# A change to a kernel

A Trainium2 kernel in Tile. Each change is traced through the code before it is run; then its result is given, and at the end why.

## The inputs

From the reference program:

~~~python
D_MODEL = 1024
BATCH = 1
SEQ = 256
DEPTH = 2
CHUNK = 64
N_A_LAYERS = DEPTH // 2
N_B_LAYERS = DEPTH - N_A_LAYERS
A_HEADS = 8
A_KEY_DIM = 128
A_VAL_DIM = D_MODEL // A_HEADS
A_FORGET_DIM = A_HEADS * A_KEY_DIM
A_IN_DIM = 2 * A_FORGET_DIM + 2 * D_MODEL
B_HEADS = 16
B_HEAD_DIM = D_MODEL // B_HEADS
B_DIM = B_HEADS * B_HEAD_DIM
B_PAST_CHUNKS = 8
B_BAND = (B_PAST_CHUNKS + 1) * CHUNK
REL_CLIP = 256
N_REL = REL_CLIP + CHUNK
FFN_DIM = -(-8 * D_MODEL // (3 * 256)) * 256
NORM_EPS = 1e-6
N_MOD = 6
MASK_VALUE = -1e30
MIN_FORGET = 1e-30
DEPTH_2 = 1
MEM_LEN = 256
EPS = 1e-6
HEAD_DIM = 64
ATTN_WIDTH = D_MODEL // 2
ATTN_Q_HEADS = ATTN_WIDTH // HEAD_DIM
ATTN_KV_HEADS = 2
ATTN_REP = ATTN_Q_HEADS // ATTN_KV_HEADS
KV_WIDTH = ATTN_KV_HEADS * HEAD_DIM
WINDOW = 128
ATTN_BLOCK = 128
SGU_WIDTH = D_MODEL - ATTN_WIDTH
SGU_GROUP_DIM = 64
SGU_GROUPS = SGU_WIDTH // SGU_GROUP_DIM
SGU_CHUNK = 128
IN_WIDTH = ATTN_WIDTH + 2 * KV_WIDTH + 2 * SGU_WIDTH
X_HEADS = 4
def setup_inputs(seed=0):
    out = dict(first_inputs(seed))
    for name, value in second_inputs(seed + 1).items():
        if name != "x":
            out[name + "_2"] = value
    return out
def setup_inputs(seed=0):
    import zlib
    import numpy as np
    out = dict(_drawn_inputs(seed))
    spreads = {}
    factors = {'norm_mix': 2.833,
     'a_out_norm': 3.177,
     'kv_norm': 8.0,
     'q_norm_2': 2.971,
     'attn_sinks_2': 3.686,
     'sgu_norm_2': 5.084,
     'norm_cross_2': 8.0,
     'norm_mem_2': 6.437,
     'cq_norm_2': 8.0,
     'ck_norm_2': 8.0,
     'norm_ffn_2': 8.0}
    for name, (base, spread) in spreads.items():
        noise = np.random.default_rng([zlib.crc32(name.encode()), seed]).standard_normal(out[name].shape)
        drawn = base * np.exp(spread * noise) if base else spread * noise
        out[name] = __import__('jax').numpy.asarray(drawn.astype(out[name].dtype))
    for name, factor in factors.items():
        out[name] = (out[name] * factor).astype(out[name].dtype)
    return out
~~~

## The kernel

This version passes the check below. Parts that the changes do not touch are left out, as marked.

~~~python
from collections import deque
from contextlib import ExitStack
from functools import partial
from itertools import chain, islice
import numpy as np
import concourse.bass as bass
import concourse.tile as tile
from concourse import mybir
from concourse.bass import ds
from concourse.masks import make_identity
F32 = mybir.dt.float32
F32R = mybir.dt.float32r
BF16 = mybir.dt.bfloat16
I32 = mybir.dt.int32
# ... lines 15 to 17 left out
AX = mybir.AxisListType
PSUM = bass.MemoryType.PSUM
DRAM = bass.MemoryType.DRAM
P = 128
D = 1024
T = 256
KC = D // P
# ... lines 25 to 27 left out
NE = 32
# ... lines 29 to 51 left out
COLS = {}
# ... lines 53 to 66 left out
def shape_constants():
# ... lines 68 to 70 left out
    for lv in LEVELS:
# ... lines 72 to 75 left out
        masks.append(np.tile(m, (4, 1)))
# ... lines 77 to 79 left out
    before = i < j
# ... lines 81 to 93 left out
def _build(ctx, tc, nc, A, out, dbg):
    cp = ctx.enter_context(tc.tile_pool(name="const", bufs=1))
    gs = ctx.enter_context(tc.tile_pool(name="stats", bufs=1))
    wp = ctx.enter_context(tc.tile_pool(name="weights", bufs=6))
    pa = ctx.enter_context(tc.tile_pool(name="acc", bufs=1, space=PSUM))
# ... lines 99 to 102 left out
    dense = ctx.enter_context(ExitStack())
    gp = dense.enter_context(tc.tile_pool(name="dense", bufs=1))
    side = ctx.enter_context(ExitStack())
    sp = side.enter_context(tc.tile_pool(name="side", bufs=1, side="right"))
# ... lines 107 to 110 left out
    crow = sp.tile([P, D], F32, tag="mt", name="crow", bufs=2)[0:1]
    nc.sync.dma_start(crow, A["rows"][:, ROWS["c"][0]:ROWS["c"][0] + D])
# ... lines 113 to 118 left out
    ones = cp.tile([P, P], F32, name="ones")
    nc.gpsimd.memset(ones, 1.0)
# ... lines 121 to 145 left out
    tp_ = [gp]
    def uid(s):
        ctr[0] += 1
        return f"{s}{ctr[0]}"
    wcount = [0]
    slots = [wp]
# ... lines 152 to 172 left out
    def split(raw, w=512, keep=lambda i: i):
        hi = gp.tile([P, w], F32R, tag="whi", name=uid("whi"), bufs=4)
        lo = gp.tile([P, w], F32R, tag="wlo", name=uid("wlo"), bufs=4)
        keep(nc.scalar.activation(hi, raw, AF.Copy))
        keep(nc.vector.tensor_sub(lo, raw, hi.bitcast(F32)))
        return hi, lo
    def mm3(o, lh, ll, rh, rl, first, last):
        nc.tensor.matmul(o, lh, rh, start=first, stop=False, skip_group_check=True)
        nc.tensor.matmul(o, lh, rl, start=False, stop=False, skip_group_check=True)
        nc.tensor.matmul(o, ll, rh, start=False, stop=last, skip_group_check=True)
    ring = deque(range(4))
    def acc_bank(shape):
        ring.rotate(-1)
        return pa.tile(shape, F32, tag=f"acc{ring[-1]}", name=uid("acc"))
# ... lines 187 to 232 left out
    def gemm_t(w, u, n=512, pool=None, ks=range(KC)):
        ps = [bank(pool) for _ in range(n // 256)]
        for _ in steps_t(w, u, ps, n, ks):
            pass
        return ps
    def flat2(pool=None):
        return [bank(pool).rearrange("p a b -> p (a b)") for _ in range(2)]
    def gemm_n(w, u, n=512, pool=None):
        ps = flat2(pool)
        for _ in steps_n(w, u, ps, n):
            pass
        return ps
    def small(tag, w=32, dt=F32, bufs=4):
        return gs.tile([P, w], dt, tag=tag, name=uid(tag), bufs=bufs)
# ... lines 247 to 257 left out
    def squares(src, n=512):
        sq = tp_[0].tile([P, n], F32, tag="sq", name=uid("sq"), bufs=2)
        nc.scalar.activation(sq, src, AF.Square)
        return sq
    def sum_squares(src, scale=None, pool=pm, tag="mm"):
        ss = pool.tile([P, T], F32, tag=tag, name=uid("ss"))
        for kk in range(4):
            sq = tp_[0].tile([P, 2, T], F32, tag="sq", name=uid("sq"), bufs=2)
            if scale is None:
                nc.scalar.activation(sq, src(kk), AF.Square)
            else:
                for k2 in range(2):
                    nc.scalar.activation(sq[:, k2, :], src(kk)[:, k2, :], AF.Square, scale=scale(2 * kk + k2))
            for k2 in range(2):
                nc.tensor.matmul(ss, ones, sq[:, k2, :], start=kk == 0 and k2 == 0, stop=kk == 3 and k2 == 1)
        return ss
    def new_u(pool=None):
        pool = pool or gp
        return (pool.tile([P, KC, T], F32R, tag="uh", name=uid("uh")),
                pool.tile([P, KC, T], F32R, tag="ul", name=uid("ul")))
    def put_u(u, k, src, gain, r, shift=None, keep=lambda i: i):
# ... lines 279 to 281 left out
        if shift is None:
            nc.scalar.activation(hi, t, AF.Copy)
# ... lines 284 to 287 left out
    def put_hl(hi, lo, src):
        nc.scalar.activation(hi, src, AF.Copy)
        nc.vector.tensor_sub(lo, src, hi.bitcast(F32))
    def hpair(kk):
        return h[:, 2 * kk:2 * kk + 2, :]
    table("silu_and_others")
    sqs = gp.tile([P, 2, T], F32, tag="sq", name="sqs", bufs=2)
    for kk in range(4):
        sq = gp.tile([P, 2, T], F32, tag="whi", name=uid("sq"), bufs=4) if kk else sqs
        nc.scalar.activation(sq, hpair(kk), AF.Square)
        if kk:
            nc.vector.tensor_add(sqs, sqs, sq)
    cb = sp.tile([P, D], F32, name="cb")
    for i in range(2):
        ps = bank(pa).rearrange("p a b -> p (a b)")
        nc.tensor.matmul(ps, ones[0:1, :], crow[:, i * 512:i * 512 + 512], start=True, stop=True)
        nc.scalar.activation(cb[:, i * 512:i * 512 + 512], ps, AF.Silu)
    modr = gp.tile([P, 14, 8], F32, name="modr")
    modc = gp.tile([P, 14, 8], F32, name="modc")
    def mod_row(w, g, j, keep=lambda i: i):
        keep(nc.vector.scalar_tensor_tensor(w, w, 1.0, cb, op0=ALU.mult, op1=ALU.mult, accum_out=modr[:, g, j:j + 1]))
    def mod_queue(g, gain=None):
        def one(j):
            w = sp.tile([P, D], F32, tag="mt", name=uid("mt"), bufs=2)
# ... lines 312 to 315 left out
        for j in range(8):
            rows_.append((g, partial(one, j)))
    def mod_need(g):
        while any(x == g for x, _ in rows_):
            rows_.popleft()[1]()
    def mod_bias(g):
        o, _ = COLS["modb"]
# ... lines 323 to 329 left out
    def residual(kk, ps, gate=None):
        if gate is None:
            nc.vector.tensor_add(hpair(kk), ps, hpair(kk))
        else:
            for k2 in range(2):
                k = 2 * kk + k2
                nc.vector.scalar_tensor_tensor(h[:, k, :], ps[:, k2, :], gate(k), h[:, k, :], op0=ALU.mult, op1=ALU.add)
# ... lines 337 to 343 left out
    def norm(outs):
        r = inv_rms(sum_squares(hpair), D)
# ... lines 346 to 349 left out
    memv_d = dp.tile([P, 2, D], F32, name="memv_d")
    um = (sp.tile([P, KC, T], F32R, name="umh"), sp.tile([P, KC, T], F32R, name="uml"))
    def mem_prepare():
        m = []
        for i in range(2):
            m.append(sp.tile([P, 4, T], F32, tag="mt", name=uid("mt"), bufs=2))
            nc.sync.dma_start(m[i], A["memT"][i * 512:i * 512 + 512].rearrange("(k p) t -> p k t", p=P))
        r = inv_rms(sum_squares(lambda kk: m[kk // 2][:, 2 * (kk % 2):2 * (kk % 2) + 2, :], None, pb, "bg"), D)
        for k in range(KC):
            late.append(partial(put_u, um, k, m[k // 4][:, k % 4, :], col("nmem", k), r))
# ... lines 360 to 363 left out
    def mem_k(hd):
        for _ in mem_k_steps(hd):
            pass
    def mem_k_steps(hd):
# ... lines 368 to 374 left out
        nc.scalar.activation(e, ps, AF.Copy)
        sq = squares(e)
        ss = pb.tile([P, T], F32, tag="bg", name=uid("ss"))
        for c in range(2):
            nc.tensor.matmul(ss, ones, sq[:, c * T:(c + 1) * T], start=c == 0, stop=c == 1)
# ... lines 380 to 383 left out
    def mem_v(c):
        for _ in mem_v_steps(c):
            pass
    def mem_v_steps(c, pool=pb):
# ... lines 388 to 394 left out
        nc.scalar.activation(e, ps, AF.Copy)
        nc.sync.dma_start(memv_d[:, :, c * 256:c * 256 + 256], e)
    fc = gp.tile([P, 3, 8], F32, name="fc")
# ... lines 398 to 403 left out
    for k2 in range(2):
        nc.tensor.matmul(ss, ones, sqs[:, k2, :], start=k2 == 0, stop=k2 == 1)
    r = inv_rms(ss, D)
    u = new_u()
    gb = gp.tile([P, 8], F32, name="gb")
# ... lines 409 to 412 left out
    fps = [[bank(pa) for _ in range(2)] for _ in range(2)]
# ... lines 414 to 418 left out
    def u_row(k):
        wm = wslot(D)
# ... lines 421 to 432 left out
        t = gp.tile([P, T], F32, tag="ut", name=uid("ut"), bufs=2)
# ... lines 434 to 440 left out
    def w_split(n):
        raw = ws[n // 4][:, 0, (2, 3, 0, 1)[n % 4] * 512:][:, :512]
        hi = gp.tile([P, 512], F32R, tag="whi", name=uid("whi"), bufs=4)
        lo = gp.tile([P, 512], F32R, tag="wlo", name=uid("wlo"), bufs=4)
        parts.append((hi, lo))
        keep(nc.scalar.activation(hi, raw, AF.Copy))
# ... lines 447 to 449 left out
    for _ in chain(islice(row_ := u_row(0), 3), w_split(0), row_, w_split(1), w_split(2)):
# ... lines 451 to 463 left out
    with tc.tile_pool(name="hgrn", bufs=1, reuse_waits="tile") as hp:
# ... lines 465 to 479 left out
        v = hp.tile([P, 2, D], F32, name="v")
        at = hp.tile([P, 8, 3, P], F32, name="at")
# ... lines 482 to 566 left out
        def v_steps(c):
            ps = flat2(pa)
            yield from steps_n(a_in(c), u, ps, whole=whole)
            for tt in range(2):
                nc.scalar.activation(v[:, tt, (c - 4) * 512:(c - 4) * 512 + 512], ps[tt], AF.Copy)
# ... lines 572 to 601 left out
        for _ in fill:
# ... lines 603 to 607 left out
        for hf in range(2):
            ss = small("oss", 8)
            pos = []
            for tt in range(2):
                po = acc_bank([P, 4, P]) if hf else pm.tile([P, 4, P], F32, tag="mm", name=uid("po"))
                pos.append(po)
# ... lines 614 to 619 left out
                for j in range(4):
                    sq = hp.tile([P, P], F32, tag="osq", name=uid("osq"), bufs=2)
                    nc.scalar.activation(sq, po[:, j, :], AF.Square, accum_out=ss[:, 4 * tt + j:4 * tt + j + 1])
            r = inv_rms(ss, P, 8, pool=gs)
            for tt in range(2):
# ... lines 625 to 633 left out
                nc.scalar.activation(oT[0][o], tp, AF.Copy, scale=col("aon"))
# ... lines 635 to 641 left out
    def ffn(layer, shift, scale, gate, filler):
# ... lines 643 to 646 left out
        with tc.tile_pool(name=f"ffn{layer}", bufs=2, reuse_waits="tile") as fp, \
                tc.tile_pool(name=f"fw{layer}", bufs=6, reuse_waits="tile") as fw:
            slots[:] = [fw] * 6 + [wp] * 6
            wcount[0] = 0
            acc = [bank(pa) for _ in range(4)]
            def second(bk, wo, hh, hl):
                for f2, half in ((0, 0), (1, 0), (0, 1), (1, 1)) if bk == 10 else ((0, 0), (0, 1), (1, 0), (1, 1)):
                        fc = bk * 2 + f2
                        hi, lo = split(wo[(bk % 2) * 2 + f2][:, half * 512:half * 512 + 512])
                        for j in range(4):
                            sl = slice(j * P, j * P + P)
                            mm3(acc[2 * half + j // 2][:, j % 2, :], hi[:, sl], lo[:, sl], hh[:, f2, :], hl[:, f2, :],
# ... lines 659 to 661 left out
            for bk in range(11):
                w = wtile([win[:, bk * 256:bk * 256 + 256], win[:, FFN + bk * 256:FFN + bk * 256 + 256]])
                if bk % 2 == 0:
                    nf = 4 if bk < 10 else 2
                    wo = wtile(wout[bk * 256:bk * 256 + nf * P, :], nf, D)
# ... lines 667 to 679 left out
            for kk in range(4):
                residual(kk, acc[kk], mcol(gate))
# ... lines 682 to 690 left out
    with tc.tile_pool(name="band", bufs=1, reuse_waits="tile") as bp:
        u = new_u()
        u1 = new_u(bp)
        r = inv_rms(sum_squares(hpair), D)
        for k in range(KC):
            put_u(u, k, h[:, k, :], mcol(13)(k), r, mcol(12)(k))
            pause(1 if k else 6)
            late.append(partial(put_u, u1, k, h[:, k, :], mcol(7)(k), r, mcol(6)(k)))
# ... lines 699 to 704 left out
        v = bp.tile([P, 2, D], F32, name="v1")
        nc.gpsimd.memset(qz[64:128, 0::2, :], 0.0)
        nc.gpsimd.memset(qz[0:64, 1::2, :], 0.0)
        def k_out(c, i, ps):
            nc.scalar.activation(kT[:, 4 * c + 2 * i:4 * c + 2 * i + 2, :], ps[i], AF.Copy)
        def v_out(c, tt, ps):
            nc.scalar.activation(v[:, tt, c * 512:c * 512 + 512], ps[tt], AF.Copy)
        def q_out(c, i, ps):
            h0 = 8 * c + 4 * i
            for e in range(2):
                rows = slice(64 * e, 64 * e + 64)
                nc.scalar.activation(qz[rows, h0 + e:h0 + 4:2, :], ps[i][rows], AF.Copy, scale=0.125)
        for c in range(2):
            ps = gemm_n(wtile(A["kv_w"][:, D + c * 512:D + c * 512 + 512]), u, pool=pa)
# ... lines 719 to 728 left out
        def pair(j):
            mx = small("mx", 16, bufs=4)
            ss_ = []
            for e in range(2):
# ... lines 733 to 740 left out
                for tt in range(2):
# ... lines 742 to 745 left out
                    ss_.append((s, nk))
# ... lines 747 to 755 left out
            for e in range(2):
# ... lines 757 to 765 left out
                else:
                    nc.scalar.activation(pT, ptp, AF.Copy)
# ... lines 768 to 774 left out
        wo, accs, outs, held = [], [], [], []
        def start_half(half):
            wo.append(wtile(A["b_w_o"][:, half * 512:half * 512 + 512]))
            accs.append([bank(pa) for _ in range(2)])
            outs.append(steps_t(wo[half], oT, accs[half]))
            if half == 0:
                held.extend([ring.pop(), ring.pop()])
            else:
                ring.extend(held)
        for step, ops in enumerate(FS):
            for _ in range(2):
# ... lines 786 to 797 left out
        for _ in memk:
            pass
        mod_need(8)
        for half in range(2):
            if len(outs) == half:
                start_half(half)
            for _ in outs[half]:
# ... lines 805 to 812 left out
    with tc.tile_pool(name="blk2", bufs=1, reuse_waits="tile") as bp:
# ... lines 814 to 818 left out
        r = inv_rms(sum_squares(hpair, lambda k: fc[:, 1, k:k + 1]), D, eps=1)
# ... lines 820 to 839 left out
        def q_out(i, ps):
            sq = squares(ps[i])
            ss = pm.tile([P, 512], F32, tag="mm", name=uid("ss"))
            nc.tensor.matmul(ss, two, sq, start=True, stop=True)
# ... lines 844 to 848 left out
        def kv_out(ps):
            sq = squares(ps[:, 0, :], T)
            ss = pb.tile([P, T], F32, tag="bg", name=uid("ss"))
            nc.tensor.matmul(ss, two, sq, start=True, stop=True)
            vT = bp.tile([P, T], F32, name="vT2")
            nc.scalar.activation(vT, ps[:, 1, :], AF.Copy)
# ... lines 855 to 860 left out
        def x1_update():
            r1 = inv_rms(sum_squares(hpair), D, pool=bp)
# ... lines 863 to 866 left out
        def ug_steps():
# ... lines 868 to 879 left out
            nc.scalar.activation(uT[:, 2:4, :], pt, AF.Copy)
            nc.scalar.activation(g[:, :, 0:256], pn, AF.Copy)
# ... lines 882 to 890 left out
            png.append(pn)
        def pair(j):
            mx = small("mx2", 24, bufs=4)
            ss_ = []
            for e in range(2):
# ... lines 896 to 900 left out
                for tt in range(2):
# ... lines 902 to 905 left out
                    ss_.append((s, nk))
# ... lines 907 to 919 left out
            for e in range(2):
# ... lines 921 to 928 left out
                else:
                    nc.scalar.activation(pT, ptp, AF.Copy)
# ... lines 931 to 935 left out
        def gating():
            vcs = []
            for tt in range(2):
                ss1 = small("ss1", 4)
# ... lines 940 to 944 left out
                vcs.append(vc)
            yield
            ssb = pb.tile([P, T], F32, tag="bg", name=uid("ss"))
            for pp in range(2):
# ... lines 949 to 961 left out
                sq = squares(sv)
                for p2 in range(2):
                    nc.tensor.matmul(ssb, ones, sq[:, p2 * T:(p2 + 1) * T], start=pp == 0 and p2 == 0, stop=pp == 1 and p2 == 1)
# ... lines 965 to 975 left out
        nc.scalar.activation(uT[:, 0:2, :], ps[1], AF.Copy)
        png = []
        fill = ug_steps()
        def fills(n):
            for _ in range(n):
# ... lines 981 to 986 left out
        for step, n in enumerate(GN):
            if step == 2:
                poa = [bank(pa) for _ in range(2)]
# ... lines 990 to 995 left out
        for kk in range(2):
            sq = squares(poa[kk])
            for k2 in range(2):
                nc.tensor.matmul(ssa, ones, sq[:, k2 * T:(k2 + 1) * T], start=kk == 0 and k2 == 0, stop=kk == 1 and k2 == 1)
        fills(100)
        memv = mem_v_steps(3, pm)
        for _ in range(MB):
# ... lines 1003 to 1015 left out
        for half in range(2):
            ps = [bank(pa) for _ in range(2)]
            halves.append((ps, steps_t(wtile(A["w_out"][:, half * 512:half * 512 + 512]), u, ps)))
        for i in range(8):
            next(halves[i // 4][1])
            for _ in range(GI[i]):
                next(gate_steps, None)
            next(x1, None)
        for half in range(2):
            for _ in halves[half][1]:
# ... lines 1026 to 1029 left out
    if True:
# ... lines 1031 to 1034 left out
        def load_head(hd):
            if hd < 4:
                mkv.append([bp.tile([P, 2, T], F32, tag=x, name=uid(x), bufs=2) for x in ("mk", "mv")])
# ... lines 1038 to 1041 left out
        bp = cross.enter_context(tc.tile_pool(name="cross", bufs=1, reuse_waits="tile"))
# ... lines 1043 to 1046 left out
        before = kconst(mc, "before")
# ... lines 1048 to 1055 left out
        def q_out(hd, ps):
            sq = squares(ps)
            ss = pm.tile([P, T], F32, tag="mm", name=uid("ss"))
            for c in range(2):
                nc.tensor.matmul(ss, ones, sq[:, c * T:(c + 1) * T], start=c == 0, stop=c == 1)
# ... lines 1061 to 1064 left out
        def head(hd):
            mx = small("mx3", 8, bufs=4)
            ss_ = []
            for tt in range(2):
# ... lines 1069 to 1072 left out
                nc.vector.tensor_reduce(mx[:, tt:tt + 1], ps, AX.X, ALU.max, negate=True)
                nc.scalar.activation(s, ps, AF.Exp, bias=mx[:, tt:tt + 1], accum_out=mx[:, 2 + tt:3 + tt])
                ss_.append(s)
# ... lines 1076 to 1084 left out
            nc.scalar.activation(pT, ptp, AF.Copy)
# ... lines 1086 to 1104 left out
        for half in range(2):
            acc = [bank(pa) for _ in range(2)]
            co.append((acc, steps_t(wtile(A["w_co"][:, half * 512:half * 512 + 512]), oT, acc)))
# ... lines 1108 to 1122 left out
        ssn = small("ssn", 4, bufs=1)
# ... lines 1124 to 1132 left out
        def row_squares(half, tt):
            ps = rows[half, tt]
            sq = gp.tile([P, 512], F32, tag="sq", name=uid("sq"), bufs=2)
            nc.scalar.activation(sq, ps, AF.Square, accum_out=ssn[:, 2 * half + tt:2 * half + tt + 1])
        xg = {}
        def row_copy(half, tt):
            xg[half, tt] = gp.tile([P, 512], F32, tag="wlo", name=uid("xg"), bufs=4)
            nc.scalar.activation(xg[half, tt], rows[half, tt], AF.Copy)
        for _ in range(4):
# ... lines 1142 to 1149 left out
        for _ in co[1][1]:
# ... lines 1151 to 1166 left out
    if True:
        slots[:] = [ra] * NA + [rw] * (NR - 1) + [wp] * 2 + [cw] * 3 + [wp] * 4 + [(gp, "uh"), (gp, "ul"), rw, (cp, "h")]
        wcount[0] = 0
        top, two = (small(x, 16, bufs=1).rearrange("p (t e) -> p t e", t=2) for x in ("top", "tl"))
        gidx, eidx = (small(x, 16, U32, 1).rearrange("p (t e) -> p t e", t=2) for x in ("gidx", "lidx"))
# ... lines 1172 to 1175 left out
        ng = small("og", 8, bufs=1).rearrange("p (t g) -> p t g", t=2)
        nc.vector.tensor_tensor(ng, iota[:, None, 0:4].to_broadcast([P, 2, 4]), gidx[:, :, 0:1].to_broadcast([P, 2, 4]), op=ALU.not_equal)
        misc = gp.tile([P, 4, 2, NE], F32, tag="rms_r256", name="misc", bufs=2)
        sel, oh, rk, gw = (misc[:, i] for i in range(4))
# ... lines 1180 to 1185 left out
        o12 = gp.tile([P, 4, 2, NE], F32, tag="rms_r256", name="o12", bufs=2)[:, 0:2].rearrange("p a b e -> p b a e")
        nc.vector.tensor_tensor(o12, iota[:, None, None, 0:NE].to_broadcast([P, 2, 2, NE]),
                                eidx[:, :, 0:2, None].to_broadcast([P, 2, 2, NE]), op=ALU.is_equal)
        nc.vector.tensor_add(oh, o12[:, :, 0, :], o12[:, :, 1, :])
        rn = inv_rms(ssn[:, 0:2], D, 2, pool=gs, keep=keep)
        acc = [bank(pa) for _ in range(4)]
        def inject(kk):
            for k2 in range(2):
                keep(nc.tensor.matmul(acc[kk][:, k2, :], ident, h[:, 2 * kk + k2, :], start=k2 == 0, stop=False, skip_group_check=True))
        for kk in range(NI):
            inject(kk)
        rps = pm.tile([P, 3, NE], F32, tag="mm", name=uid("rk"))
        nc.tensor.matmul(rps[:, 0:2, :], before, oh, start=True, stop=False, skip_group_check=True)
        nc.tensor.matmul(rps[:, 1, :], ones, oh[:, 0, :], start=False, stop=True, skip_group_check=True)
        nc.vector.scalar_tensor_tensor(rk, rps[:, 0:2, :], 1.0, oh, op0=ALU.add, op1=ALU.mult)
        def select(es):
            gsel = gp.tile([P, 2, 2, CAP], F32, tag="rms_v256", name=uid("gsel"))
            for tt in range(2):
                nc.vector.tensor_tensor(gsel[:, tt], rk[:, tt, es, None].to_broadcast([P, 2, CAP]),
                                        iota[:, None, 1:CAP + 1].to_broadcast([P, 2, CAP]), op=ALU.is_equal)
            return gsel
        gsel = select(slice(0, 2))
        lgg = small("lgg", 8, bufs=1).rearrange("p (t e) -> p t e", t=2)
        nc.vector.tensor_copy(lgg, lg[:, :, 0:4])
        for kk in range(NI, 4):
            inject(kk)
        low.close()
        pr = ctx.enter_context(tc.tile_pool(name="ring", bufs=4, space=PSUM, reuse_waits="tile"))
        def ring(shape):
            return pr.tile(shape, F32, tag="r", name=uid("r"))
        def gather(gsel, g):
            xe = [gp.tile([P, 4, P], F32, tag="sq", name=uid("xe"), bufs=2) for _ in range(2)]
            yield [x[:, k, :] for x in xe for k in range(4)]
            for k0 in range(0, KC, g):
                ps = ring([P, g, P])
                for k in range(k0, k0 + g):
                    for tt in range(2):
                        keep(nc.tensor.matmul(ps[:, k - k0, :], xg[k // 4, tt][:, k % 4 * P:k % 4 * P + P],
                                              gsel[:, tt].rearrange("p e s -> p (e s)"), start=tt == 0, stop=tt == 1))
                for k in range(k0, k0 + g):
                    nc.scalar.activation(xe[k // 4][:, k % 4, :], ps[:, k - k0, :], AF.Copy, scale=col("nf2", k))
                yield
        def load_in(src, n=4):
            w = {}
            for nm in ("w1", "w3"):
                for kh in range(2):
                    ts = [wslot(512) for _ in range(2)]
                    for k in range(0, 4, n):
                        for e in range(2):
                            k0 = (4 * kh + k) * P
                            nc.sync.dma_start(ts[e][:, k:k + n, :], src(nm, e)[k0:k0 + n * P].rearrange("(k p) n -> p k n", p=P))
                    for e in range(2):
                        for k in range(4):
                            w[nm, e, 4 * kh + k] = ts[e][:, k, :]
            return w
        def load_out(src, cuts=(0, 512, D)):
            w = {}
            for o, o2 in zip(cuts, cuts[1:]):
                if o % 512 == 0:
                    ts = [wslot(512) for _ in range(2)]
                for e in range(2):
                    nc.sync.dma_start(ts[e][:, :, o % 512:o % 512 + o2 - o], src("w2", e)[:, o:o2].rearrange("(k p) n -> p k n", p=P))
                    for c in range(4):
                        w[e, o // 512, c] = ts[e][:, c, :]
            return w
        def hidden(w, xe, rs, feed=(), ahead=(), between=None, n=512):
            feed, ahead = iter(feed), iter(ahead)
            hps = [ring([P, 512]) for _ in range(2)]
            for i, nm in enumerate(("w1", "w3")):
                for k in range(KC):
                    for e in range(2):
                        keep(nc.tensor.matmul(hps[i][e * 64:e * 64 + 64, :], xe[k][:, e * 64:e * 64 + 64],
                                              w[nm, e, k], start=k == 0, stop=k == KC - 1))
                    for _ in range(next(ahead, 0)):
                        next(feed, None)
                    if i == 0 and k == 1 and between:
                        between()
            rs = rs()
            hs = gp.tile([P, 512], F32, tag="whi", name=uid("hs"), bufs=4)
            nc.scalar.activation(hs, hps[0], AF.Silu, scale=rs)
# ... lines 1266 to 1273 stand in the diff
                    keep(nc.tensor.transpose(tp[:, c, :], hs[:, (o + c) * P:(o + c) * P + P], ident))
                nc.scalar.activation(hT[:, o:o + n], tp, AF.Copy)
            return hT
        def outputs(w, hT, scat, cuts=(0, 512, D), last=False, done=None):
            def scatter(o, o2, ys):
                for k in range(o // P, o2 // P):
                    keep(nc.tensor.matmul(acc[k // 2][:, k % 2, :], ys[:, k * P - o:k * P - o + P], scat,
                                          start=False, stop=last, skip_group_check=True))
                if done and o2 % 256 == 0:
                    done(o2 // 256 - 1)
            after = None
            for o, o2 in zip(cuts, cuts[1:]):
                n = o2 - o
                yp = ring([P, n])
                for c in range(4):
                    for e in range(2):
                        keep(nc.tensor.matmul(yp[e * 64:e * 64 + 64, :], hT[:, c, e * 64:e * 64 + 64],
                                              w[e, o // 512, c][:, o % 512:o % 512 + n], start=c == 0, stop=c == 3))
                ys = gp.tile([P, 512], F32, tag="whi", name=uid("ys"), bufs=4)
                nc.scalar.activation(ys[:, :n], yp, AF.Copy)
                if after:
                    after()
                after = partial(scatter, o, o2, ys)
            return after
        def scatter_matrix(gsel, es):
            gwt = gp.tile([P, 2, 2, CAP], F32, tag="rms_t256", name=uid("gwt"))
            for tt in range(2):
                nc.vector.tensor_mul(gwt[:, tt], gsel[:, tt], gw[:, tt, es, None].to_broadcast([P, 2, CAP]))
            tp = ring([P, T + 1])
            for tt in range(2):
                keep(nc.tensor.matmul(tp[:, T:], gsel[:, tt].rearrange("p e s -> p (e s)"), rn[:, tt:tt + 1], start=tt == 0, stop=tt == 1))
            for tt in range(2):
                keep(nc.tensor.transpose(tp[:, tt * P:tt * P + P], gwt[:, tt].rearrange("p e s -> p (e s)"), ident))
            sc = gp.tile([P, T + 1], F32, tag="ut", name=uid("sc"), bufs=2)
            nc.vector.tensor_copy(sc, tp)
# ... lines 1309 to 1318 stand in the diff
            next(feed)
        gt = small("gt", 16, bufs=1).rearrange("p (a t) -> p a t", t=2)
        eg = small("eg", 8, bufs=1).rearrange("p (t e) -> p t e", t=2)
        nc.vector.scalar_tensor_tensor(gt[:, 0, :], top[:, :, 0], -1.0, rn, op0=ALU.mult, op1=ALU.mult)
        for tt in range(2):
            nc.scalar.activation(eg[:, tt], lgg[:, tt], AF.Exp, scale=rn[:, tt:tt + 1], bias=gt[:, 0, tt:tt + 1],
                                 accum_out=gt[:, 1, tt:tt + 1])
        nc.vector.reciprocal(gt[:, 2, :], gt[:, 1, :])
        nc.vector.tensor_sub(gt[:, 3, :], two[:, :, 1], two[:, :, 0])
        nc.vector.tensor_mul(gt[:, 3, :], gt[:, 3, :], rn)
        nc.scalar.activation(gt[:, 4, :], gt[:, 3, :], AF.Exp)
        nc.vector.tensor_scalar_add(gt[:, 5, :], gt[:, 4, :], 1.0)
        nc.vector.reciprocal(gt[:, 5, :], gt[:, 5, :])
        nc.vector.tensor_mul(gt[:, 6, :], gt[:, 5, :], gt[:, 2, :])
        nc.vector.tensor_mul(gt[:, 7, :], gt[:, 4, :], gt[:, 5, :])
        nc.vector.tensor_mul(gt[:, 7, :], gt[:, 7, :], gt[:, 2, :])
        for tt in range(2):
            nc.vector.tensor_scalar_mul(o12[:, tt, 0, :], o12[:, tt, 0, :], gt[:, 6, tt:tt + 1])
# ... lines 1337 to 1368 stand in the diff
                feed = gather(gsel, 4)
                xe = next(feed)
                next(feed)
# ... lines 1372 to 1379 stand in the diff
                with tc.For_i(0, NE, 2) as e0:
                    gsel = select(ds(e0, 2))
                    xe, *_ = gather(gsel, 4)
                    sc, rs = scatter_matrix(gsel, ds(e0, 2))
                    wcount[0] = 0
                    src = lambda nm, e: A[nm][ds(e0 + e, 1)].rearrange("o k n -> (o k) n")
                    hT = turned(hidden(load_in(src), xe, lambda: rs))
                    outputs(load_out(src), hT, sc, last=True)()
            for kk in range(4):
                write(kk)
def arrange(inputs):
    g = {k: np.asarray(v) for k, v in inputs.items()}
    a = {}
    a["modT"] = np.ascontiguousarray(np.concatenate([g["mod_w"][0].T, g["mod_w"][1].T, g["kv_mod_w"].T]).reshape(14, D, D))
    pair = np.concatenate([np.concatenate([np.arange(64) + 64 * j, np.arange(64) + 64 * (j + 4)]) for j in range(4)])
    vec = {"nm0": g["norm_mix"][0], "nf0": g["norm_ffn"][0], "nm1": g["norm_mix"][1], "nf1": g["norm_ffn"][1],
           "kvn": g["kv_norm"], "lb": g["a_lb"][0], "modb": np.concatenate([g["mod_b"][0], g["mod_b"][1], g["kv_mod_b"]]),
           "aon": g["a_out_norm"][0],
           "nm2": g["norm_mix_2"], "qn": np.tile(g["q_norm_2"], 2), "kn": np.tile(g["k_norm_2"], 2),
           "ona": g["out_norm_attn_2"][pair], "ons": g["out_norm_sgu_2"], "ncr": g["norm_cross_2"],
           "nmem": g["norm_mem_2"], "cqn": g["cq_norm_2"], "ckn": g["ck_norm_2"], "nf2": g["norm_ffn_2"],
           "fin": g["final_norm"]}
    a["cols"] = np.ascontiguousarray(np.concatenate([vec[n].reshape(COLS[n][1], P).T for n in COLS], 1))
    rows = {"c": g["c"][0], "sgun": g["sgu_norm_2"], "sink": g["attn_sinks_2"]}
    a["rows"] = np.ascontiguousarray(np.concatenate([rows[n] for n in ROWS])[None])
    a["consts"] = shape_constants()
    a["xT"] = np.ascontiguousarray(g["x"][0].T)
    a["memT"] = np.ascontiguousarray(g["mem_2"][0].T)
    for n in ("ffn_w_in", "ffn_w_out", "kv_w"):
        a[n] = np.ascontiguousarray(g[n])
    for n in ("a_w_in", "a_w_out", "b_w_q", "b_w_o"):
        a[n] = np.ascontiguousarray(g[n][0])
    for n in ("w_cq", "w_ck", "w_cv", "w_co", "w1", "w3", "w2", "sgu_b"):
        a[n] = np.ascontiguousarray(g[n + "_2"])
    wi = g["w_in_2"]
    a["w_in"] = np.ascontiguousarray(np.concatenate([wi[:, pair], wi[:, 512:]], 1))
    wo = g["w_out_2"]
    a["w_out"] = np.ascontiguousarray(np.concatenate([wo[pair], wo[512:]]))
    rb = g["b_rel_bias"][0]
    rel = np.arange(T)[None, :] - P - np.arange(P)[:, None]
    a["relb"] = np.ascontiguousarray(rb[np.clip(rel, -256, 63) + 256].transpose(2, 0, 1))
    a["sgu_wT"] = np.ascontiguousarray(g["sgu_w_2"].transpose(0, 2, 1))
    a["wr"] = np.ascontiguousarray(np.concatenate(
        [g["w_router_group_2"], g["w_router_group_2"], g["w_router_expert_2"].transpose(1, 0, 2).reshape(D, NE),
        ], 1))
    return a
def kernel(**inputs):
    import concourse.bacc as bacc
    from concourse.bass_utils import run_bass_kernel_spmd
    arrays = arrange(inputs)
    nc = bacc.Bacc("TRN2", target_bir_lowering=False, num_devices=1)
    A = {n: nc.dram_tensor("in_" + n, a.shape, mybir.dt.from_np(a.dtype), kind="ExternalInput").ap()
         for n, a in arrays.items()}
    o = nc.dram_tensor("out_y", (D, T), F32, kind="ExternalOutput").ap()
    with tile.TileContext(nc) as tc:
        build(tc, A, o)
    r = run_bass_kernel_spmd(nc, [{"in_" + n: a for n, a in arrays.items()}], core_ids=[0])
    return np.ascontiguousarray(r.results[0]["out_y"].T)[None]
~~~

## The check

Each version is built for the chip and then run in the instruction-level simulator with its race detector on. The run must end, and the outputs must be finite and agree with the reference within bounds. A version can fail by a data race, a semaphore race, a deadlock, NaN or inf, wrong values, a read of memory that it has not written, or a refusal by the build. The simulator fills memory that was never written with NaN and refuses most reads of bytes that still belong to an earlier tile. Tile gives a tile its slot at its first write; tiles of one tag take their slots in the order in which the code first writes them, while other ready work may be reordered; a deadlock over slots is found when the kernel is built. The race detector takes semaphore waits and drains, with what follows from them, as order. Queue order serves between TensorE's matmuls and transposes, except in the row-tile case below; on another engine it does not order a compute instruction's write after an earlier compute instruction's read, whatever the distance. It also counts as data races, when nothing orders them, two engines on one PSUM bank and 32-partition quadrant, reads included; two matmuls from different row tiles of one tiling mode into one bank and quadrant; and two Pool instructions in which different Q7 cores both read or both write the same 16 partitions, the cores being counted from each operand's start partition. A wait on an engine's compute instruction covers its earlier compute instructions. Most reads of SBUF or PSUM bytes last written under another tensor's name are refused, padding included.

## Change 1, to the kernel above

~~~diff
--- before.py
+++ after.py
@@ -1266,8 +1266,8 @@
             for o in range(0, 512, n):
                 nc.vector.scalar_tensor_tensor(hs[:, o:o + n], hps[1][:, o:o + n], rs, hs[:, o:o + n], op0=ALU.mult, op1=ALU.mult)
             return hs
-        def turned(hs, n=4):
-            hT = gp.tile([P, 4, P], F32, tag="whi", name=uid("hT"), bufs=4)
+        def turned(hs, n=4, tag="whi"):
+            hT = gp.tile([P, 4, P], F32, tag=tag, name=uid("hT"), bufs=2 if tag == "sq" else 4)
             for o in range(0, 4, n):
                 tp = ring([P, n, P])
                 for c in range(n):
@@ -1309,10 +1309,11 @@
             return sc[:, :T], sc[:, T:]
         outv = out.rearrange("(k p) t -> p k t", p=P)
         def write(kk):
-            t = gp.tile([P, 2, T], F32, tag="sq", name=uid("o"), bufs=2)
-            nc.scalar.activation(t[:, 0, :], acc[kk][:, 0, :], AF.Copy)
-            nc.vector.tensor_copy(t[:, 1, :], acc[kk][:, 1, :])
-            nc.sync.dma_start(outv[:, 2 * kk:2 * kk + 2, :], t)
+            t = [gp.tile([P, T], F32, tag=x, name=uid("o")) for x in ("uh", "ul")]
+            nc.scalar.activation(t[0], acc[kk][:, 0, :], AF.Copy)
+            nc.vector.tensor_copy(t[1], acc[kk][:, 1, :])
+            for k2 in range(2):
+                nc.sync.dma_start(outv[:, 2 * kk + k2, :], t[k2])
         feed = gather(gsel, 1)
         xe = next(feed)
         for _ in range(AH[0]):
@@ -1337,32 +1338,26 @@
             nc.vector.scalar_tensor_tensor(gw[:, tt, :], o12[:, tt, 1, :], gt[:, 7, tt:tt + 1], o12[:, tt, 0, :],
                                            op0=ALU.mult, op1=ALU.add)
         tap("gw", gw)
-        cnt = small("cnt", 8, F32, 1)
-        cps = ring([P, NE])
-        nc.tensor.matmul(cps, ones, oh[:, 0, :], start=True, stop=False)
-        nc.tensor.matmul(cps, ones, oh[:, 1, :], start=False, stop=True)
-        nc.vector.tensor_reduce(cnt[:, 0:1], cps, AX.X, ALU.max)
-        cnti = small("cnti", 1, I32, 1)
-        nc.vector.tensor_copy(cnti, cnt[:, 0:1])
-        most = nc.values_load(cnti[0:1, 0:1], min_val=0, max_val=T)
         def weights(e0):
             return lambda nm, e: A[nm][e0 + e]
         ahead, after = AH[1:], None
         sc = rs = None
+        held = []
         for e0 in range(0, NE, 2):
-            last = e0 == NE - 2
-            cuts = (0, 256, 512, 768, 896, D) if last else (0, 512, D)
+            last, late2 = e0 == NE - 2, e0 >= NE - 4
             w = load_in(weights(e0), LK if last else 4)
-            w2 = load_out(weights(e0), cuts)
+            if not late2:
+                w2 = load_out(weights(e0))
             if e0 == 0:
                 sr = []
                 hs = hidden(w, xe, lambda: sr.extend(scatter_matrix(gsel, slice(0, 2))) or sr[1], feed, ahead)
                 sc, rs = sr
             else:
                 hs = hidden(w, xe, lambda: rs, between=after, n=256 if last else 512)
+                after = None
             scat = sc
             if last:
-                hT = turned(hs, 2)
+                hT = turned(hs, 2, "sq")
             else:
                 es = slice(e0 + 2, e0 + 4)
                 gsel = select(es)
@@ -1372,8 +1367,23 @@
                 hT = turned(hs)
                 next(feed)
                 sc, rs = scatter_matrix(gsel, es)
-            after = outputs(w2, hT, scat, cuts, last, write if last else None)
-        after()
+            if late2:
+                held.append((hT, scat))
+            else:
+                after = outputs(w2, hT, scat)
+            if e0 == 0:
+                cnt = small("cnt", 8, F32, 1)
+                cps = ring([P, NE])
+                nc.tensor.matmul(cps, ones, oh[:, 0, :], start=True, stop=False)
+                nc.tensor.matmul(cps, ones, oh[:, 1, :], start=False, stop=True)
+                nc.vector.tensor_reduce(cnt[:, 0:1], cps, AX.X, ALU.max)
+                cnti = small("cnti", 1, I32, 1)
+                nc.vector.tensor_copy(cnti, cnt[:, 0:1])
+                most = nc.values_load(cnti[0:1, 0:1], min_val=0, max_val=T)
+        cuts = (0, 512, D), (0, 256, 512, 768, 896, D)
+        w2 = [load_out(weights(NE - 4 + 2 * i), cuts[i]) for i in range(2)]
+        outputs(w2[0], *held[0])()
+        outputs(w2[1], *held[1], cuts[1], True, write)()
         with tc.If(most > CAP):
             with tc.For_i(CAP, T, CAP):
                 nc.vector.tensor_scalar_add(rk, rk, -float(CAP))
~~~

### Trace

1. Hunks in order.
   - `turned` takes a `tag`. Its tile stays [P,4,P] F32, with bufs 2 under "sq" and 4 under "whi".
   - `write` swaps one [P,2,T] tile of "sq" for two [P,T] tiles, "uh" and "ul", and makes two DMAs instead of one.
   - The `cnt`/`cps`/`cnti`/`values_load` block leaves the place before the loop. `held`, `late2` and `after = None` appear. Loads of w2 for e0 = 28 and 30 are skipped in the loop. The last `turned` uses "sq".
   - At the loop's end, hT and scat are held for 28 and 30, and the count block runs at e0 = 0. After the loop come two `load_out` and two `outputs` calls.

2. Does "sq" hold what it must?
   - Its tiles are `xe` pairs, [P,4,P] F32, 2 KiB each, bufs=2. At e0=28 `gather` takes both slots for expert pair 30, after `hidden(28)` has read the older pair.
   - At e0=30 `hidden` reads both, then `turned(hs, 2, "sq")` takes the first slot. Every xe read sits in `hidden`, ahead of it in program order. No further xe is made before the `If`.
   - hT(30) is read by `outputs(w2[1], ...)`, and no tile of "sq" is written between, since `write` no longer uses that tag. The lifetimes fit two slots.

3. Does "whi" (4 slots) deadlock with hT(28) held?
   - First writes in order: ys26a, ys26b, hs28, hT28, hs30, ys28a, ys28b, ys30 0 to 4.
   - hs30 needs ys26a free. Its scatter is called inside `outputs` of 26, at the second cut.
   - ys28a needs ys26b free. Its scatter is `between` of `hidden(28)`. ys28b needs hs28 free, and `turned(hs)` reads that last.
   - One ys30 tile needs hT28 free. Its last reader is the second cut of `outputs(w2[0])`, already issued earlier.
   - The remaining ys30 tiles need hs30, ys28a and ys28b, all consumed before. Each wait points back in the program, so no cycle arises here.

4. Are both scatter matrices alive? "ut" has bufs=2.
   - At e0=28 `scat = sc` is the tile for 28, and `scatter_matrix(gsel, es)` makes the tile for 30 in the slot of 26. The readers of 26 end with `between` in `hidden(28)`.
   - `held` then keeps exactly two. The next "ut" tile appears only inside the `If`. `rs` for 30 is column T of sc30, read by `hidden(30)`. Two slots are enough.

5. The deferred scatter.
   - Trip 0: `after` None, then set by `outputs`. Trip 2: `between=after` runs it once, then `after = None`, then `outputs` sets it again.
   - Trip 26 sets it, and trip 28 runs it and leaves None. Trip 30 passes `between=None`, and `if i == 0 and k == 1 and between` skips it.
   - After the loop, `outputs(w2[0], *held[0])()` calls the last scatter of 28, and `outputs(w2[1], ...)()` that of 30. No contribution is lost or doubled: 16 pairs, each scattered over 8 chunks.

6. Arguments and accumulation.
   - `outputs(w2[1], *held[1], cuts[1], True, write)` binds w, hT, scat, cuts, last, done. `held[1]` is (hT30, sc30), and `load_out(weights(NE - 4 + 2 * i), cuts[i])` gives experts 28, 29 and then 30, 31.
   - Cuts 0, 256, 512, 768, 896, 1024 call `write` at 256, 512, 768 and 1024, so kk is 0 to 3. Cut 896 calls nothing, and `acc[3]` is complete only at 1024.
   - The first accumulate into each acc bank comes from `inject`, where k2=0 has start=True. The Trainium skill says on PSUM that such a matmul clears the bank's bits and that later ones overwrite or add per bit. Every scatter is start=False, so moving scatter 28 later changes only placement.

7. Weight slots.
   - Before, each trip took 8 + 4 tiles. Now trips 28 and 30 take 8 each and the end takes 8 at once. The total is 192 in both versions.
   - The list holds NA + (NR−1) + 2 + 3 + 4 + 4 entries, so at least 12 even with small NA and NR, whose values are left out. The 8 w2 tiles alive together therefore do not come round on themselves. The slots they take over held weights read by `hidden(28)`, `hidden(30)` or earlier work, none of which depends on w2.

8. Can `write` in "uh"/"ul" collide with a w2 tile placed there?
   - The slot list includes `(gp, "uh"), (gp, "ul")`. Which of the 192 tiles lands there depends on NA and NR. Suppose the worst: w2[1]'s second half (columns 512 on) sits in "uh".
   - `write(0)` runs after the second cut's yp matmuls in program order, while cuts 512, 768 and 896 still read that tile. Its first write must wait for those matmuls.
   - Do those matmuls wait on `write(0)`? They read hT30 and the weights and write a ring bank. ys goes to "whi" by a separate ACT copy, and later scatters write `acc[1]` to `acc[3]`. Nothing reads the output tile but its DMA, and `acc[0]` is not written again before the `If`.
   - The printed `keep` calls around here wrap TensorE instructions, not the copies of `write`. Other ready ACT work may go ahead, so the wait ends. The cost is lost overlap, with no cycle.

9. The output tile itself.
   - [P,T] F32 is 1 KiB in a slot sized for [P,KC,T], 8 KiB, so space does not grow. `t[0]` is fully written by ACT and `t[1]` by DVE; each DMA reads only its own tile into `outv[:, 2*kk+k2, :]`, shape [P,T], so shapes match.
   - With one buffer, `write(1)` must await the DMA of `write(0)`, a wait Tile derives from slot reuse.
   - ACT and DVE both read bank `acc[kk]`. The two halves belong to one PSUM tensor, and Tile serializes same-bank accesses of two engines within a tensor, so splitting the SBUF destination does not remove that order.

10. The count block moved to the end of trip 0.
   - `oh` is a view of `misc`, "rms_r256" with bufs=2, shared with `o12`. In the printed lines no third tile of the tag is made before the block, and nothing rewrites `oh`.
   - `cps` is [P,NE] in ring tag "r", 4 banks. It follows the yp tiles of pair 0, which ACT copies drain, and precedes `hps` of pair 2. DVE `tensor_reduce` reads it and frees it. The pending `after` needs no ring tile.
   - start=True then start=False cover the same full region, so the sum is the column count over both token halves. `cnti` is written by DVE and then loaded; it is never rewritten, and `most` is defined before `tc.If`.

11. The conditional block.
   - It reuses "sq", "whi", "ut" and the weight slots after all held tiles have been read. Its repeated `write(kk)` writes the same DRAM rows, and Tile tracks that order for t and `out`. `acc` gets more scatters only after the first writes have read it.
   - `rk` is altered only here, past every earlier `select`.

12. Weighing. The riskiest new access is the output tile in "uh"/"ul" while late weights may occupy the slot. It closes because the matmuls reading w2[1] depend on nothing `write` produces. Held tiles fit their rings exactly, arguments bind properly, and every scatter happens once. The forecast is that the version passes, with the left-out slot helper as the residual doubt.

Verdict before the run: it passes the check (chance of passing: 86 in 100).

### Result

The version passed the check.

## Why change 1 passed

A near version deadlocked:

~~~text
DeadlockException: Deadlock detected!
Tile hT2481_13740 (needed by I-13744, InstActivation from kernel.py::1275) is waiting for a slot of tag 'wlo' of pool 'dense' (bufs=4); all of that tag's slots are held by xg2002_11471, xg2003_11473, xg2006_11485, xg2007_11487.
If the tiles on a line above must be live at the same time, raise bufs= for their tag or give some of them another tag.
  line 1444, in kernel: with tile.TileContext(nc) as tc:
~~~

From that version to this one:

~~~diff
--- before.py
+++ after.py
@@ -1268,5 +1268,5 @@
             return hs
         def turned(hs, n=4, tag="whi"):
-            hT = gp.tile([P, 4, P], F32, tag=tag, name=uid("hT"), bufs=4)
+            hT = gp.tile([P, 4, P], F32, tag=tag, name=uid("hT"), bufs=2 if tag == "sq" else 4)
             for o in range(0, 4, n):
                 tp = ring([P, n, P])
@@ -1310,5 +1310,5 @@
         outv = out.rearrange("(k p) t -> p k t", p=P)
         def write(kk):
-            t = [gp.tile([P, T], F32, tag="wlo", name=uid("o"), bufs=4) for _ in range(2)]
+            t = [gp.tile([P, T], F32, tag=x, name=uid("o")) for x in ("uh", "ul")]
             nc.scalar.activation(t[0], acc[kk][:, 0, :], AF.Copy)
             nc.vector.tensor_copy(t[1], acc[kk][:, 1, :])
@@ -1358,5 +1358,5 @@
             scat = sc
             if last:
-                hT = turned(hs, 2, "wlo")
+                hT = turned(hs, 2, "sq")
             else:
                 es = slice(e0 + 2, e0 + 4)
~~~

The fragile place is the home of the last pair's `hT`. It must have a slot while `hT` of pair 28 is still held in "whi", and its slot must already be free of readers.

The near run shows the wrong home. It asked for `hT` in "wlo", and the message says all four slots were held by xg tiles. These are `xg[half, tt] = gp.tile(... tag="wlo" ... bufs=4)`, two halves by two token tiles. They cannot be released there, because `xe, *_ = gather(gsel, 4)` inside the later `tc.For_i(0, NE, 2)` still reads them. That work comes after the pending `hT`, so the wait is circular.

This version calls `turned(hs, 2, "sq")`. That tag has two slots, holding the two `xe` tiles of pair 30, whose last readers are the w1 and w3 matmuls in `hidden(30)`. Those precede the first `hT` write, and `bufs=2 if tag == "sq" else 4` matches the tag's other tiles. `write` has also left "wlo" for "uh" and "ul". In "wlo" it would likely have met the same xg tiles (not run, since the build stopped at `hT`).

The deciding rule, from the message and the check's text, is that a tile needs a slot at its first write, and a tag whose slots all have later readers that cannot go before that write gives none.

On a chip. No chip run of this version is shown, and a pass in the simulator leaves that open.

The trace in hindsight. Step 2 decided it: `xe` is read out by `hidden(30)` before `hT` takes "sq".

Step 3 is false at "The remaining ys30 tiles need hs30, ys28a and ys28b". Five cuts give five ys tiles, so four remain. In the trace's slot order the last needs the first ys30, whose scatter runs after the second cut's copy. The conclusion stands.

Step 11 lists the tiles the conditional block reuses but omits that its `gather` still reads the four xg tiles, the fact the near version fell over.

Steps 7 and 8 rest on the left-out `wslot`, NA and NR. The pass settles for the build and simulator that the late w2 loads and the "uh"/"ul" output tiles neither deadlock nor race, but not which weights sit there.

To carry over. When a tile is moved to another tag's slots, find the last reader of every tile in those slots, including reads inside a later conditional or loop. Here "wlo" is held to the end by such reads, while "sq" is free after `hidden`.
